# A change to a kernel

A Trainium2 kernel in Tile for eight cores. Each change is traced through the code before it is run; then its result is given, and at the end why.

## The inputs

From the reference program:

~~~python
D_MODEL = 1024
BATCH = 1
SEQ = 512
DEPTH = 2
EXPAND = 2
D_INNER = EXPAND * D_MODEL
HEAD_DIM = 64
ROPE_THETA = 500000.0
ROPE_DIM = HEAD_DIM // 4
BLOCK = 128
EPS = 1e-6
DA_WIDTH = D_INNER // 2
DA_VDIM = 2 * HEAD_DIM
DA_HEADS = DA_WIDTH // DA_VDIM
HG_WIDTH = D_INNER - DA_WIDTH
HG_EXPAND = 128
HG_HEADS = HG_WIDTH // HG_EXPAND
HG_CHUNK = 64
SW_HEADS = D_INNER // HEAD_DIM
SW_KV_HEADS = SW_HEADS // 8
SW_WINDOW = 128
N_EVEN = (DEPTH + 1) // 2
N_ODD = DEPTH // 2
EVEN_SIZES = (DA_WIDTH, DA_WIDTH, DA_WIDTH, DA_WIDTH,
              HG_WIDTH, HG_WIDTH, HG_WIDTH, HG_WIDTH, HG_WIDTH)
ODD_SIZES = (D_INNER, SW_KV_HEADS * HEAD_DIM, SW_KV_HEADS * HEAD_DIM, D_INNER)
EVEN_IN = sum(EVEN_SIZES)
ODD_IN = sum(ODD_SIZES)
kernel_name = "hybrid_diffattn_hgrn2_swa_encoder"
_drawn_inputs = setup_float32
def setup_float32(seed: int = 0) -> dict:
    key = jax.random.key(0)
    ks = jax.random.split(key, 16)
    f32 = jnp.float32
    nrm = lambda k, shp, sc: jax.random.normal(k, shp, f32) * sc
    return {
        "x": nrm(ks[0], (BATCH, SEQ, D_MODEL), 1.0),
        "norm_even": 1.0 + nrm(ks[1], (N_EVEN, D_MODEL), 0.02),
        "w_in_even": nrm(ks[2], (N_EVEN, D_MODEL, EVEN_IN), D_MODEL ** -0.5),
        "lambda_qk": nrm(ks[3], (N_EVEN, 4, HEAD_DIM), 0.1),
        "subln_w": 1.0 + nrm(ks[4], (N_EVEN, DA_VDIM), 0.02),
        "hgrn_norm_w": 1.0 + nrm(ks[5], (N_EVEN, HG_EXPAND), 0.02),
        "hgrn_lb_logits": nrm(ks[6], (2, N_EVEN, HG_WIDTH), 0.5),
        "w_out_even": nrm(ks[7], (N_EVEN, D_INNER, D_MODEL), D_INNER ** -0.5),
        "norm_odd": 1.0 + nrm(ks[8], (N_ODD, D_MODEL), 0.02),
        "w_in_odd": nrm(ks[9], (N_ODD, D_MODEL, ODD_IN), D_MODEL ** -0.5),
        "sink_logits": nrm(ks[10], (N_ODD, SW_HEADS), 0.5),
        "w_out_odd": nrm(ks[11], (N_ODD, D_INNER, D_MODEL), D_INNER ** -0.5),
        "final_norm": 1.0 + nrm(ks[12], (D_MODEL,), 0.02),
    }
def setup_float32(seed=0):
    import zlib
    import numpy as np
    out = dict(_drawn_inputs(seed))
    spreads = {}
    factors = {'norm_even': 3.165,
     'lambda_qk': 8.0,
     'subln_w': 8.0,
     'hgrn_norm_w': 6.455,
     'norm_odd': 8.0,
     'sink_logits': 8.0,
     'final_norm': 2.893}
    for name, (base, spread) in spreads.items():
        noise = np.random.default_rng([zlib.crc32(name.encode()), seed]).standard_normal(out[name].shape)
        drawn = base * np.exp(spread * noise) if base else spread * noise
        out[name] = __import__('jax').numpy.asarray(drawn.astype(out[name].dtype))
    for name, factor in factors.items():
        out[name] = (out[name] * factor).astype(out[name].dtype)
    return out
def setup_inputs():
    return {k: jnp.asarray(v).astype(jnp.bfloat16) for k, v in setup_float32(0).items()}
~~~

## The kernel

This version passes the check below. Parts that the changes do not touch are left out, as marked.

~~~python
import numpy as np
# ... lines 2 to 13 stand in the diff
EPS = 1e-6
LAM_INIT = 0.2
HLEV = (1, 2, 4, 8, 16, 32, 64)
def input_shard_spec():
    return {"w_out_even": (None, None, "hbm"), "w_out_odd": (None, None, "hbm"),
            "sink_logits": (None, ("core_a", "core_b", "hbm"))}
def _consts():
    ident = np.eye(128, dtype=np.float32)
    scat = np.zeros((3, 2, 128, 128), np.float32)
    for m, pairs in enumerate((((0, 0), (1, 64)), ((2, 0), (3, 64)), ((4, 0), (4, 64)))):
        for grp, base in pairs:
            for d in range(16):
                scat[m, 0, 16 * grp + d, base + d] = 1.0
            for d in range(8):
                scat[m, 1, 16 * grp + d + 8, base + d] = -1.0
                scat[m, 1, 16 * grp + d, base + d + 8] = 1.0
    scat = scat.transpose(2, 0, 1, 3).reshape(128, 768)
    p = np.arange(128)[:, None]
    f = np.arange(128)[None, :]
    m_prev = np.where(f >= p, 0.0, -1e30)
    m_next = np.where(f <= p, 0.0, -1e30)
# ... lines 35 to 37 left out
    S = np.zeros((128, 512), np.float32)
    for base in range(0, 80, 8):
        C[base:base + 8] = np.cos(ang) - 1.0
        S[base:base + 8] = np.sin(ang)
    ones = np.ones((128, 128), np.float32)
# ... lines 43 to 48 left out
def kernel(tc, ins, outs):
# ... lines 50 to 55 left out
    V, A, G, T = nc.vector, nc.scalar, nc.gpsimd, nc.tensor
    dma = nc.sync.dma_start
    def mm(out, lhsT, rhs, start, stop):
        T.matmul(out, lhsT, rhs, start=start, stop=stop, skip_group_check=True)
    with tc.sbuf_pool(name="sb", bufs=1) as sb, tc.sbuf_pool(name="wk", bufs=2) as wk:
# ... lines 61 to 75 left out
        w_f = sb.tile([128, 8, 128], BF, name="w_f")
        w_b = sb.tile([128, 8, 128], BF, name="w_b")
        w_q = sb.tile([128, 8, 128], BF, name="w_q")
        w_v = sb.tile([128, 8, 256], BF, name="w_v")
        w_qa = sb.tile([128, 8, 128], BF, name="w_qa")
        w_ka = sb.tile([128, 8, 128], BF, name="w_ka")
# ... lines 82 to 85 left out
        mk = sb.tile([128, 7, 128], U8, name="mk")
# ... lines 87 to 101 left out
        dma(out=xr[:], in_=x[0, bass.ds(grp * 128, 128), bass.ds(half * 512, 512)])
        wo_e = sb.tile([128, 16, 512], BF, name="wo_e")
        for c in (1, 0):
            dma(out=wo_e[:, c * 8:(c + 1) * 8, :], in_=wo1[0, c * 1024:(c + 1) * 1024, :].rearrange("(k p) c -> p k c", p=128))
        w2q = sb.tile([128, 8, 256], BF, name="w2q")
        w2k = sb.tile([128, 8, 2, 64], BF, name="w2k")
        w2g = sb.tile([128, 8, 320], BF, name="w2g")
        kvo = grp * 64
        wload(w2q[:], w2, pid * 256, 256)
        wload(w2k[:, :, 0, :], w2, kvo + 2048, 64)
        wload(w2g[:, :, 0:256], w2, pid * 256 + 2560, 256)
        wload(w2g[:, :, 256:320], w2, kvo + 2304, 64)
        sink = sb.tile([128, 4], BF, name="sink")
        dma(out=sink[:], in_=ins["sink_logits"][:, :].to_broadcast([128, 4]))
        wfin = sb.tile([128, 512], BF, name="wfin")
        dma(out=wfin[:], in_=ins["final_norm"][bass.ds(half * 512, 512)].unsqueeze(0).to_broadcast([128, 512]))
        wo_o = sb.tile([128, 16, 512], BF, name="wo_o")
        for c in range(2):
            dma(out=wo_o[:, c * 8:(c + 1) * 8, :], in_=wo2[0, c * 1024:(c + 1) * 1024, :].rearrange("(k p) c -> p k c", p=128))
        identb, m_prev, m_next = cb[:, 0:128], cb[:, 128:256], cb[:, 256:384]
# ... lines 122 to 138 stand in the diff
            def nxt(role, banks, dt=F32):
                i = rot.get(role, 0)
                rot[role] = i + 1
                return bank(banks[i % len(banks)], dt)
            pj = lambda: nxt("pj", (0, 1))
# ... lines 144 to 153 stand in the diff
            V.tensor_copy(nv[:], pv[:, 0:8])
# ... lines 155 to 191 stand in the diff
                for k in range(8):
                    mm(o[:, 0:n], hT[:, k, t * 128:(t + 1) * 128], w[:, k, 0:n], k == 0, k == 7)
# ... lines 194 to 334 stand in the diff
            V.tensor_copy(nv2[:], pv2[:, 0:6])
            V.tensor_scalar(nv2[:, 0:1], nv2[:, 0:1], 0.5 * (1.0 - LAM_INIT), None, ALU.mult)
            V.tensor_scalar(nv2[:, 1:2], nv2[:, 1:2], 0.5, None, ALU.mult)
            lprod = sb.tile([128, 2, 64], F32, name="lprod")
            lam4 = lamt[:].rearrange("p (a two) b -> p a two b", two=2)
            V.tensor_mul(lprod[:], lam4[:, :, 0, :], lam4[:, :, 1, :])
            lsum = sb.tile([128, 2], F32, name="lsum")
            V.reduce_sum(lsum[:], lprod[:], axis=AX.X)
            lexp = sb.tile([128, 2], F32, name="lexp")
            A.activation(lexp[:], lsum[:], AF.Exp)
            nlam = sb.tile([128, 1], F32, name="nlam")
            V.scalar_tensor_tensor(nlam[:], lexp[:, 1:2], -LAM_INIT, lexp[:, 0:1], ALU.add, ALU.subtract)
            G.tensor_copy(w2k[:, :, 1, :], w2k[:, :, 0, :])
            w_r2 = sb.tile([128, 8, 128], BF, name="w_r2")
            G.memset(w_r2[:, :, 80:128], 0.0)
            G.tensor_copy(w_r2[:, :, 0:64].rearrange("p k (c d) -> p k c d", c=4), w2q[:].rearrange("p k (c d) -> p k c d", c=4)[:, :, :, 0:16])
            G.tensor_copy(w_r2[:, :, 64:80], w2k[:, :, 0, 0:16])
            def dup_evac(dst, src, scale):
                s3 = src.rearrange("p (g f) -> p g f", g=4)
# ... lines 354 to 366 stand in the diff
                for t in range(4):
                    V.scalar_tensor_tensor(on[:, t, :], o_ap[:, t, :], rs_[:, t:t + 1], g2[:, t, goff:goff + 128], ALU.mult, ALU.mult)
                    T.transpose(pt_[:, t * 128:(t + 1) * 128], on[:, t, :], ident)
                oT = sb.tile([128, 8, 128], FH, name=name)
                dup_evac(oT, pt_[:, 0:512], scale)
                oR = sb.tile([128, 8, 128], FH, name=name + "r")
# ... lines 373 to 414 stand in the diff
                mm(py[:, d * 128:(d + 1) * 128], xr[:, d * 128:(d + 1) * 128], identb, False, False)
            for part, src in ((1, ohR), (0, oaR)):
                for s in range(8):
                    for d in range(4):
# ... lines 419 to 426 stand in the diff
            for d in range(4):
# ... lines 428 to 466 stand in the diff
                A.activation(vo[:, t, 0:64], o[:, 256:320], AF.Copy, scale=rso[:, t:t + 1])
                th = wk.tile([128, 256], F32, name="thg")
                A.activation(th[:], o[:, 0:256], AF.Tanh, scale=rso2[:, t:t + 1])
# ... lines 470 to 506 stand in the diff
                p_ = pT2[hh]
                po2 = nxt("o2", (0, 1))
                for b in range(4):
                    k0_, k1_ = win[b]
                    for k in range(k0_, k1_):
                        qo = (b - win[k][0]) * 128
                        mm(po2[:, b * 66:(b + 1) * 66], p_[:, k, qo:qo + 128], vo[:, k, :], k == k0_, k == k1_ - 1)
                es = wk.tile([128, 4], F32, name="es")
                A.activation(es[:], nm2[hh][:], AF.Exp, scale=0.125, bias=sinkf[:, hh:hh + 1])
                pov = po2[:, 0:264].rearrange("p (b v) -> p b v", b=4)
                sm = wk.tile([128, 4], F32, name="sm")
                V.tensor_tensor(sm[:], pov[:, :, 64], es[:], ALU.add)
# ... lines 519 to 528 stand in the diff
                for b in range(4):
                    T.transpose(pt_[:, b * 128:(b + 1) * 128], ob[j][:, b, :], ident)
                o2T = sb.tile([128, 8, 128], FH, name=f"o2T{j}")
                dup_evac(o2T, pt_[:, 0:512], one1[:, 0:1])
# ... lines 533 to 581 stand in the diff
~~~

## The check

Each version is built for the chip and then run in the instruction-level simulator with its race detector on. The run must end, and the outputs must be finite and agree with the reference within bounds. A version can fail by a data race, a semaphore race, a deadlock, NaN or inf, wrong values, a read of memory that it has not written, or a refusal by the build. The simulator fills memory that was never written with NaN and refuses most reads of bytes that still belong to an earlier tile. Tile gives a tile its slot at its first write; tiles of one tag take their slots in the order in which the code first writes them, while other ready work may be reordered; a deadlock over slots is found when the kernel is built.

## Change 1, to the kernel above

~~~diff
--- before.py
+++ after.py
@@ -2,12 +2,14 @@
 import ml_dtypes
 from concourse import mybir
 import concourse.bass as bass
-from concourse.kernels.custom_comms.mesh import tile_mesh_allgather_device, tile_mesh_alltoall_device
+from concourse.kernels.custom_comms.mesh import tile_mesh_alltoall_device
 RG = [list(range(8))]
 BF = mybir.dt.bfloat16
 FH = mybir.dt.float16
 F32 = mybir.dt.float32
 U8 = mybir.dt.uint8
+I32 = mybir.dt.int32
+ENG = {mybir.EngineType.PE, mybir.EngineType.Activation, mybir.EngineType.DVE, mybir.EngineType.Pool}
 AF = mybir.ActivationFunctionType
 ALU = mybir.AluOpType
 AX = mybir.AxisListType
@@ -122,17 +124,28 @@
         ident, ones = ch[:, 0:128], ch[:, 128:256]
         scat = lambda m, r: ch[:, 256 + (2 * m + r) * 128:384 + (2 * m + r) * 128]
         Ct, St = ch[:, 1024:1536], ch[:, 1536:2048]
-        nhalf = sb.tile([128, 8], F32, name="nhalf")
-        V.memset(nhalf[:], -0.5)
+        scr = sb.tile([128, 512], BF, name="scr")
+        V.memset(scr[:], 0.0)
         ones32 = sb.tile([128, 128], F32, name="ones32")
         V.memset(ones32[:], 1.0)
-        scr = sb.tile([128, 512], BF, name="scr")
-        V.memset(scr[:], 0.0)
         def rstd_of(out, ss, scale, n):
-            t_ = wk.tile([128, 8], F32, name="rs_t")
-            V.tensor_scalar(t_[:, 0:n], ss, scale, EPS, ALU.mult, ALU.add)
-            G.tensor_tensor(out, t_[:, 0:n], nhalf[:, 0:n], ALU.pow)
-        with tc.psum_pool(name="psA", bufs=1) as psp:
+            u = wk.tile([128, 8], F32, name="rs_u")[:, 0:n]
+            w = wk.tile([128, 8], F32, name="rs_w")[:, 0:n]
+            y = wk.tile([128, 8], F32, name="rs_y")[:, 0:n]
+            V.tensor_scalar(u, ss, scale, EPS, ALU.mult, ALU.add)
+            V.tensor_scalar(w.bitcast(I32), u.bitcast(I32), 1, None, ALU.logical_shift_right)
+            V.tensor_scalar(y.bitcast(I32), w.bitcast(I32), -1, 0x5F3759DF, ALU.mult, ALU.add)
+            for i in range(3):
+                V.scalar_tensor_tensor(w, y, -0.5, u, ALU.mult, ALU.mult)
+                V.tensor_mul(w, w, y)
+                V.scalar_tensor_tensor(out if i == 2 else y, w, 1.5, y, ALU.add, ALU.mult)
+        def gather(pairs):
+            with tc.collective(replica_groups=RG, shared_outs=[o for o, _ in pairs], sems=len(pairs)) as cc:
+                for (o, i), sem in zip(pairs, cc.sems):
+                    cc.remote_dma_broadcast_einops(o, i, remote_sem=sem, repeat="R p f -> S p R f")
+                for (o, i), sem in zip(pairs, cc.sems):
+                    cc.wait_inc(sem, 16, acquire=[o])
+        with tc.psum_pool(name="psA", bufs=1) as psp, tc.manual_schedule(engines=ENG):
             def bank(i, dt=F32):
                 return psp.tile([128, 512] if dt == F32 else [128, 1024], dt, name=f"b{i}", tag=f"b{i}", bufs=1)
             rot = {}
@@ -144,10 +157,24 @@
             tp = lambda dt: nxt("t", (2,), dt)
             hp = lambda: nxt("h", (3, 4))
             sp_ = lambda: nxt("S", (5, 6))
-            op_ = lambda: nxt("o", (7,))
-            pw = hp()
-            for i in range(5):
-                mm(pw[:], scr[:, 0:128], scr[:], True, True)
+            def warm(n):
+                pw = nxt("w", (7,))
+                for i in range(n):
+                    mm(pw[:], scr[:, 0:128], scr[:], True, True)
+            warm(5)
+            w_r = sb.tile([128, 8, 128], BF, name="w_r")
+            G.memset(w_r[:, :, 64:128], 0.0)
+            qz = sb.tile([128, 2, 512], FH, name="qz")
+            G.memset(qz[64:128, 0, :], 0.0)
+            G.memset(qz[0:64, 1, :], 0.0)
+            qz2 = [sb.tile([128, 2, 512], FH, name=f"qz2{j}") for j in range(2)]
+            for j in range(2):
+                G.memset(qz2[j][64:128, 0, :], 0.0)
+                G.memset(qz2[j][0:64, 1, :], 0.0)
+            vo = sb.tile([128, 4, 66], FH, name="vo")
+            G.memset(vo[:, :, 64:66], 1.0)
+            one1 = sb.tile([128, 1], F32, name="one1")
+            G.memset(one1[:], 1.0)
             pv = tp(BF)
             T.transpose(pv[:, 0:8], vec[0:8, :], identb[0:8, 0:8])
             nv = sb.tile([128, 8], F32, name="nv")
@@ -155,37 +182,29 @@
             hT = sb.tile([128, 8, 512], FH, name="hT", tag="hT")
             ssx = sb.tile([128, 4], F32, name="ssx")
             for t in range(4):
-                pt = bank((2, 7, 5, 6)[t], BF)
+                pt = bank((5, 6, 3, 4)[t], BF)
                 for k in range(8):
                     T.transpose(pt[:, k * 128:(k + 1) * 128], xs[t][:, k * 128:(k + 1) * 128], identb)
                 ts = slice(t * 128, (t + 1) * 128)
-                V.tensor_tensor(hT[:, 0:5, ts], pt[:, 0:640].rearrange("p (k c) -> p k c", k=5),
-                                nv[:, 0:5].unsqueeze(2).to_broadcast([128, 5, 128]), ALU.mult)
-                for k in range(5, 8):
-                    A.activation(hT[:, k, ts], pt[:, k * 128:(k + 1) * 128], AF.Copy, scale=nv[:, k:k + 1])
-            for t in range(4):
                 junk = wk.tile([128, 1024], BF, name="junk")
                 A.activation(junk[:], xs[t], AF.Square, accum_out=ssx[:, t:t + 1])
+                V.tensor_tensor(hT[:, 0:7, ts], pt[:, 0:896].rearrange("p (k c) -> p k c", k=7),
+                                nv[:, 0:7].unsqueeze(2).to_broadcast([128, 7, 128]), ALU.mult)
+                A.activation(hT[:, 7, ts], pt[:, 896:1024], AF.Copy, scale=nv[:, 7:8])
             rsx = sb.tile([128, 4], F32, name="rsx")
             rstd_of(rsx[:], ssx[:], 1.0 / 1024, 4)
-            def bcast_tok(r, name):
+            def diag_tok(r):
                 dgt = sb.tile([128, 4, 128], F32, name="dgt", tag="dgt")
-                for t in range(4):
-                    V.tensor_scalar(dgt[:, t, :], identb, r[:, t:t + 1], None, ALU.mult)
-                return dgt
-            dg = bcast_tok(rsx, "rbc")
-            prb = op_()
-            mm(prb[:], ones32[:], dg[:].rearrange("p t c -> p (t c)"), True, True)
-            rbc = sb.tile([128, 512], F32, name="rbc")
-            A.activation(rbc[:], prb[:], AF.Copy)
+                V.tensor_tensor(dgt[:], identb.unsqueeze(1).to_broadcast([128, 4, 128]), r.unsqueeze(2).to_broadcast([128, 4, 128]), ALU.mult)
+                return dgt[:].rearrange("p t c -> p (t c)")
+            dg = diag_tok(rsx[:])
             rsh = sb.tile([128, 4], F32, name="rshx")
             V.tensor_scalar(rsh[:], rsx[:], 0.5, None, ALU.mult)
-            rs8 = sb.tile([128, 4], F32, name="rs8")
-            V.tensor_scalar(rs8[:], rsx[:], 0.125, None, ALU.mult)
-            def proj_cols(w):
+            hk = lambda k: hT[:, k, :]
+            def proj_cols(w_k, h_k, last=True):
                 o = pj()
                 for k in range(8):
-                    mm(o[:], w[:, k, :], hT[:, k, :], k == 0, k == 7)
+                    mm(o[:], w_k(k), h_k(k), k == 0, last and k == 7)
                 return o
             def proj_tok(w, t, n):
                 o = pj()
@@ -194,141 +213,191 @@
                 return o
             QQ = sb.tile([128, 2, 512], FH, name="QQ")
             KK = sb.tile([128, 2, 512], FH, name="KK")
-            Tl = {}
-            h = 1
-            while h <= 256:
-                Tl[h] = sb.tile([128, 3, 512 // h], F32, name=f"T{h}")
-                h *= 2
-            def gate(w, tplane, kplane):
-                z = proj_cols(w)
-                zn = wk.tile([128, 512], F32, name="zn")
+            Tl = {1 << i: sb.tile([128, 2, 512 >> i], F32, name=f"T{1 << i}") for i in range(9)}
+            zf = proj_cols(lambda k: w_f[:, k, :], hk)
+            zb = proj_cols(lambda k: w_b[:, k, :], hk)
+            prb = bank(7)
+            mm(prb[:], ones32[:], dg, True, True)
+            rbc = sb.tile([128, 512], F32, name="rbc")
+            A.activation(rbc[:], prb[:], AF.Copy)
+            def znorm(z):
+                zn = sb.tile([128, 512], F32, name="zn", tag="zn", bufs=3)
                 V.tensor_tensor(zn[:], z[:], rbc[:], ALU.mult)
-                th_ = wk.tile([128, 512], F32, name="th")
+                th_ = sb.tile([128, 512], F32, name="th", tag="th", bufs=3)
                 A.activation(th_[:], zn[:], AF.Tanh, scale=0.5)
-                V.tensor_scalar(Tl[1][:, tplane, :], th_[:], 0.5, 0.5, ALU.mult, ALU.add)
-                V.tensor_scalar(KK[:, kplane, :], th_[:], -0.5, 0.5, ALU.mult, ALU.add)
-            gate(w_f, 1, 0)
-            gate(w_b, 0, 1)
-            G.tensor_copy(Tl[1][:, 2, :], Tl[1][:, 0, :])
-            zq = proj_cols(w_q)
-            zqn = wk.tile([128, 512], F32, name="zn")
-            V.tensor_tensor(zqn[:], zq[:], rbc[:], ALU.mult)
-            thq = wk.tile([128, 512], F32, name="th")
-            A.activation(thq[:], zqn[:], AF.Tanh, scale=0.5)
+                return zn, th_
+            _, thf = znorm(zf)
+            _, thb = znorm(zb)
+            G.tensor_copy(w_r[:, :, 0:32].rearrange("p k (c d) -> p k c d", c=2), w_qa[:].rearrange("p k (c d) -> p k c d", c=2)[:, :, :, 0:16])
+            G.tensor_copy(w_r[:, :, 32:64].rearrange("p k (c d) -> p k c d", c=2), w_ka[:].rearrange("p k (c d) -> p k c d", c=2)[:, :, :, 0:16])
+            zq = proj_cols(lambda k: w_q[:, k, :], hk)
+            pr = proj_cols(lambda k: w_r[:, k, :], hk)
+            V.tensor_scalar(Tl[1][:, 1, :], thf[:], 0.5, 0.5, ALU.mult, ALU.add)
+            V.tensor_scalar(KK[:, 0, :], thf[:], -0.5, 0.5, ALU.mult, ALU.add)
+            zqn, thq = znorm(zq)
+            V.tensor_scalar(Tl[1][:, 0, :], thb[:], 0.5, 0.5, ALU.mult, ALU.add)
+            A.activation(KK[:, 1, :], thb[:], AF.Copy, scale=-0.5, bias=0.5)
             q2 = sb.tile([128, 512], FH, name="q2")
             V.scalar_tensor_tensor(q2[:], thq[:], 1.0, zqn[:], ALU.add, ALU.mult)
+            V.tensor_mul(QQ[:, 1, :], q2[:], Tl[1][:, 1, :])
+            G.tensor_mul(QQ[:, 0, :], q2[:], Tl[1][:, 0, :])
             k0 = sb.tile([128, 512], FH, name="k0")
-            G.tensor_add(k0[:], KK[:, 0, :], KK[:, 1, :])
-            V.tensor_mul(QQ[:], q2[:].unsqueeze(1).to_broadcast([128, 2, 512]), Tl[1][:, 0:2, :])
-            def pair(tl, n, h):
+            V.tensor_tensor(k0[:], KK[:, 0, :], KK[:, 1, :], ALU.add)
+            def next_totals(h):
+                tv = Tl[h][:].rearrange("p a (b two) -> p a b two", two=2)
+                V.tensor_tensor(Tl[2 * h][:], tv[:, :, :, 0], tv[:, :, :, 1], ALU.mult)
+            next_totals(1)
+            ra = sb.tile([128, 512], FH, name="ra", tag="ra")
+            rb = sb.tile([128, 512], FH, name="rb", tag="rb")
+            V.tensor_tensor(ra[:], pr[:], Ct, ALU.mult)
+            V.tensor_tensor(rb[:], pr[:], St, ALU.mult)
+            def add_rope(o, m, ra_, rb_):
+                mm(o[:], scat(m, 0), ra_[:], False, False)
+                mm(o[:], scat(m, 1), rb_[:], False, True)
+            def halves(ap, h):
+                return ap.rearrange("p (b two h) -> p b two h", two=2, h=h)
+            def pair(tl, h):
                 a = tl[:]
-                return bass.AP(a.tensor, a.offset, [list(a.ap[0]), [2 * h, n // (2 * h)], [512 + h, 2], [1, h]])
-            def tsel(tl, base, nb, h):
+                return bass.AP(a.tensor, a.offset, [list(a.ap[0]), [2 * h, 256 // h], [512 + h, 2], [1, h]])
+            def tsel(tl, nb, h):
                 a = tl[:]
-                return bass.AP(a.tensor, a.offset + base, [list(a.ap[0]), [2, nb // 2], [nb - 1, 2], [0, h]])
+                return bass.AP(a.tensor, a.offset + 1, [list(a.ap[0]), [2, nb // 2], [nb - 1, 2], [0, h]])
             Ad = sb.tile([128, 4, 128], FH, name="Ad")
             Ao = sb.tile([128, 4, 512], FH, name="Ao")
-            pd = hp()
-            for c in range(4):
-                mm(pd[:, c * 128:(c + 1) * 128], k0[:, c * 128:(c + 1) * 128], q2[:, c * 128:(c + 1) * 128], True, True)
-            A.activation(Ad[:].rearrange("p c t -> p (c t)"), pd[:], AF.Copy)
-            pend = None
-            h = 1
-            li = 0
-            while h <= 256:
+            lev = {}
+            def diag_mm():
+                pd = hp()
+                for c in range(4):
+                    mm(pd[:, c * 128:(c + 1) * 128], k0[:, c * 128:(c + 1) * 128], q2[:, c * 128:(c + 1) * 128], True, True)
+                A.activation(Ad[:].rearrange("p c t -> p (c t)"), pd[:], AF.Copy)
+            def level_mm(i):
+                h = 1 << i
                 if h <= 64:
                     pl = hp()
+                    lev[i] = pl
                     for c in range(4):
                         cs = slice(c * 128, (c + 1) * 128)
-                        oc = pl[:, cs].rearrange("p (b two h) -> p b two h", two=2, h=h)
-                        qb = QQ[:, 0, cs].rearrange("p (b two h) -> p b two h", two=2, h=h)
-                        qf = QQ[:, 1, cs].rearrange("p (b two h) -> p b two h", two=2, h=h)
+                        oc, qb, qf = halves(pl[:, cs], h), halves(QQ[:, 0, cs], h), halves(QQ[:, 1, cs], h)
                         mm(oc[:, :, 1, :], KK[:, 0, cs], qf[:, :, 1, :], True, True)
                         mm(oc[:, :, 0, :], KK[:, 1, cs], qb[:, :, 0, :], True, True)
-                    cur = (li, pl)
-                    li += 1
-                else:
-                    cur = None
-                    n = h
-                    for b0 in range(0, 512, 2 * h):
-                        for s2 in range(b0, b0 + 2 * h, 256):
-                            pl = hp()
-                            for s in (s2, s2 + 128):
-                                c = s // 128
-                                left = s < b0 + h
-                                t0 = b0 + h if left else b0
-                                o0 = (s - s2) // 128 * 256
-                                mm(pl[:, o0:o0 + n], KK[:, 0 if left else 1, s:s + 128], QQ[:, 1 if left else 0, t0:t0 + n], True, True)
-                            for s in (s2, s2 + 128):
-                                c = s // 128
-                                left = s < b0 + h
-                                t0 = b0 + h if left else b0
-                                o0 = (s - s2) // 128 * 256
-                                A.activation(Ao[:, c, t0:t0 + n], pl[:, o0:o0 + n], AF.Copy)
-                if pend is not None:
-                    V.copy_predicated(Ad[:], mk[:, pend[0]:pend[0] + 1, :].to_broadcast([128, 4, 128]), pend[1][:].rearrange("p (c t) -> p c t", c=4))
-                pend = cur
-                if h < 256:
-                    nb = 512 // h
-                    qv, kv = pair(QQ, 512, h), pair(KK, 512, h)
-                    V.tensor_tensor(qv, qv, tsel(Tl[h], 1, nb, h), ALU.mult)
-                    V.tensor_tensor(kv, kv, tsel(Tl[h], nb + 1, nb, h), ALU.mult)
-                    tv = Tl[h][:].rearrange("p a (b two) -> p a b two", two=2)
-                    G.tensor_tensor(Tl[2 * h][:], tv[:, :, :, 0], tv[:, :, :, 1], ALU.mult)
-                h *= 2
-            def rope_rows(w, h_k):
-                o = pj()
-                for k in range(8):
-                    mm(o[:], w[:, k, :], h_k(k), k == 0, k == 7)
-                ra = sb.tile([128, 512], FH, name="ra", tag="ra")
-                rb = sb.tile([128, 512], FH, name="rb", tag="rb")
-                V.tensor_tensor(ra[:], o[:], Ct, ALU.mult)
-                V.tensor_tensor(rb[:], o[:], St, ALU.mult)
-                return ra, rb
-            def proj_rope(w_k, h_k, m, rr):
-                o = pj()
-                for k in range(8):
-                    mm(o[:], w_k(k), h_k(k), k == 0, False)
-                mm(o[:], scat(m, 0), rr[0][:], False, False)
-                mm(o[:], scat(m, 1), rr[1][:], False, True)
-                return o
-            def fill_q(qz, o, rb_):
-                V.tensor_tensor(qz[0:64, 0, :], o[0:64, :], rb_[0:64, :], ALU.mult)
-                V.tensor_tensor(qz[64:128, 1, :], o[64:128, :], rb_[64:128, :], ALU.mult)
-            def fill_k(kz, o, rb_):
-                V.tensor_tensor(kz[:, 0, :], o[:], rb_[:], ALU.mult)
-                G.tensor_copy(kz[:, 1, :], kz[:, 0, :])
-                G.memset(kz[64:65, 0, :], 1.0)
-                G.memset(kz[0:1, 1, :], 1.0)
-            def neg_max_row(pm, nm16, qz, c):
+                    return
+                n = h
+                for b0 in range(0, 512, 2 * h):
+                    for s2 in range(b0, b0 + 2 * h, 256):
+                        pl = hp()
+                        todo = []
+                        for s in (s2, s2 + 128):
+                            left = s < b0 + h
+                            t0 = b0 + h if left else b0
+                            o0 = (s - s2) // 128 * 256
+                            mm(pl[:, o0:o0 + n], KK[:, 0 if left else 1, s:s + 128], QQ[:, 1 if left else 0, t0:t0 + n], True, True)
+                            todo.append((s // 128, t0, o0))
+                        for c, t0, o0 in todo:
+                            A.activation(Ao[:, c, t0:t0 + n], pl[:, o0:o0 + n], AF.Copy)
+            def merge(i):
+                V.copy_predicated(Ad[:], mk[:, i:i + 1, :].to_broadcast([128, 4, 128]), lev[i][:].rearrange("p (c t) -> p c t", c=4))
+            def update(i):
+                h = 1 << i
+                nb = 512 // h
+                qv = pair(QQ, h)
+                V.tensor_tensor(qv, qv, tsel(Tl[h], nb, h), ALU.mult)
+                t4 = Tl[h][:].rearrange("p a (b two) -> p a b two", two=2)
+                for plane, side, tf in ((0, 0, t4[:, 1, :, 1]), (1, 1, t4[:, 0, :, 0])):
+                    kv = halves(KK[:, plane, :], h)[:, :, side, :]
+                    G.tensor_tensor(kv, kv, tf.unsqueeze(2).to_broadcast([128, nb // 2, h]), ALU.mult)
+            kz = sb.tile([128, 2, 512], FH, name="kz")
+            vh = sb.tile([128, 4, 128], FH, name="vh")
+            va = sb.tile([128, 4, 128], FH, name="va")
+            g2 = sb.tile([128, 4, 256], FH, name="g2")
+            nm16 = [sb.tile([128, 4], FH, name=f"nm16{c}") for c in range(2)]
+            pm = {}
+            def fill_q(qz_, o, rb_):
+                V.tensor_tensor(qz_[0:64, 0, :], o[0:64, :], rb_[0:64, :], ALU.mult)
+                V.tensor_tensor(qz_[64:128, 1, :], o[64:128, :], rb_[64:128, :], ALU.mult)
+            def fill_k(kz_, o, rb_):
+                V.tensor_tensor(kz_[:, 0, :], o[:], rb_[:], ALU.mult)
+                A.activation(kz_[:, 1, :], kz_[:, 0, :], AF.Copy)
+                G.memset(kz_[64:65, 0, :], 1.0)
+                G.memset(kz_[0:1, 1, :], 1.0)
+            def neg_max_row(pm_, nm, qz_, c):
                 r = 64 * (1 - c)
                 for b in range(4):
-                    mm(pm[r:r + 1, b * 128:(b + 1) * 128], nm16[:, b:b + 1], ident, True, True)
-                A.activation(qz[r:r + 1, c, :], pm[r:r + 1, :], AF.Copy)
-            hk = lambda k: hT[:, k, :]
-            w_r = sb.tile([128, 8, 128], BF, name="w_r")
-            G.memset(w_r[:, :, 64:128], 0.0)
-            G.tensor_copy(w_r[:, :, 0:32].rearrange("p k (c d) -> p k c d", c=2), w_qa[:].rearrange("p k (c d) -> p k c d", c=2)[:, :, :, 0:16])
-            G.tensor_copy(w_r[:, :, 32:64].rearrange("p k (c d) -> p k c d", c=2), w_ka[:].rearrange("p k (c d) -> p k c d", c=2)[:, :, :, 0:16])
-            qz = sb.tile([128, 2, 512], FH, name="qz")
-            G.memset(qz[64:128, 0, :], 0.0)
-            G.memset(qz[0:64, 1, :], 0.0)
-            kz = sb.tile([128, 2, 512], FH, name="kz")
-            rr = rope_rows(w_r, hk)
-            fill_q(qz, proj_rope(lambda k: w_qa[:, k, :], hk, 0, rr), rbc)
-            fill_k(kz, proj_rope(lambda k: w_ka[:, k, :], hk, 1, rr), rbc)
-            vh = sb.tile([128, 4, 128], FH, name="vh")
-            va = sb.tile([128, 4, 128], FH, name="va")
-            for t in range(4):
+                    mm(pm_[r:r + 1, b * 128:(b + 1) * 128], nm[:, b:b + 1], ident, True, True)
+                A.activation(qz_[r:r + 1, c, :], pm_[r:r + 1, :], AF.Copy)
+            def vproj(t):
                 o = proj_tok(w_v, t, 256)
                 A.activation(vh[:, t, :], o[:, 0:128], AF.Copy, scale=rsh[:, t:t + 1])
                 A.activation(va[:, t, :], o[:, 128:256], AF.Copy, scale=rsx[:, t:t + 1])
-            g2 = sb.tile([128, 4, 256], FH, name="g2")
-            for t in range(4):
+            def gproj(t):
                 o = proj_tok(w_g, t, 256)
                 th = wk.tile([128, 256], F32, name="thg")
                 A.activation(th[:], o[:, 0:256], AF.Tanh, scale=rsh[:, t:t + 1])
                 V.scalar_tensor_tensor(g2[:, t, :], th[:], 1.0, o[:, 0:256], ALU.add, ALU.mult)
+            def da_max(c, bs):
+                for b in bs:
+                    s_ = sp_()
+                    mm(s_[:], qz[:, c, b * 128:(b + 1) * 128], kz[:, c, :], True, True)
+                    V.tensor_reduce(nm16[c][:, b:b + 1], s_[:], AX.X, ALU.max, negate=True)
+            pT = [sb.tile([128, 4, 512], FH, name=f"pT{c}") for c in range(2)]
+            def da_exp(c):
+                for k in range(4):
+                    s_ = sp_()
+                    mm(s_[:], kz[:, c, k * 128:(k + 1) * 128], qz[:, c, :], True, True)
+                    A.activation(pT[c][:, k, :], s_[:], AF.Exp, scale=0.125)
+            diag_mm()
+            level_mm(0)
+            pq = proj_cols(lambda k: w_qa[:, k, :], hk, False)
+            add_rope(pq, 0, ra, rb)
+            update(0)
+            next_totals(2)
+            level_mm(1)
+            merge(0)
+            pk = proj_cols(lambda k: w_ka[:, k, :], hk, False)
+            add_rope(pk, 1, ra, rb)
+            update(1)
+            fill_q(qz, pq, rbc)
+            next_totals(4)
+            level_mm(2)
+            merge(1)
+            update(2)
+            vproj(0)
+            vproj(1)
+            fill_k(kz, pk, rbc)
+            next_totals(8)
+            level_mm(3)
+            merge(2)
+            update(3)
+            vproj(2)
+            vproj(3)
+            next_totals(16)
+            level_mm(4)
+            merge(3)
+            update(4)
+            next_totals(32)
+            next_totals(64)
+            next_totals(128)
+            da_max(0, (0, 1))
+            gproj(0)
+            level_mm(5)
+            merge(4)
+            update(5)
+            da_max(0, (2, 3))
+            pm = bank(7)
+            neg_max_row(pm, nm16[0], qz, 0)
+            gproj(1)
+            level_mm(6)
+            merge(5)
+            update(6)
+            da_max(1, (0, 1))
+            gproj(2)
+            level_mm(7)
+            merge(6)
+            update(7)
+            da_max(1, (2, 3))
+            gproj(3)
+            neg_max_row(pm, nm16[1], qz, 1)
+            level_mm(8)
+            da_exp(0)
             pv2 = tp(BF)
             T.transpose(pv2[:, 0:6], vec2[0:6, :], identb[0:6, 0:6])
             nv2 = sb.tile([128, 6], F32, name="nv2")
@@ -354,13 +423,12 @@
                 d4 = dst[:].rearrange("p (g a) f -> p g a f", a=2)
                 A.activation(d4[:, :, 0, :], s3, AF.Copy, scale=scale)
                 V.tensor_scalar(d4[:, :, 1, :], s3, scale, None, ALU.mult)
-            def head_out(o_ap, goff, scale, name):
-                ssq = wk.tile([128, 4], F32, name="ssq")
+            def square_sum(dst, src):
                 jk = wk.tile([128, 128], BF, name="jk")
-                for t in range(4):
-                    A.activation(jk[:], o_ap[:, t, :], AF.Square, accum_out=ssq[:, t:t + 1])
+                A.activation(jk[:], src, AF.Square, accum_out=dst)
+            def head_out(o_ap, ssq, goff, scale, name):
                 rs_ = wk.tile([128, 4], F32, name="rsh")
-                rstd_of(rs_[:], ssq[:], 1.0 / 128, 4)
+                rstd_of(rs_[:], ssq, 1.0 / 128, 4)
                 V.tensor_mul(rs_[:], rs_[:], rsx[:])
                 on = wk.tile([128, 4, 128], FH, name="on")
                 pt_ = tp(FH)
@@ -373,42 +441,37 @@
                 tile_mesh_alltoall_device(tc, oR[:], oT[:], replica_groups=RG)
                 return oR
             po = hp()
+            ssqh = sb.tile([128, 4], F32, name="ssqh")
             for b in range(4):
                 for c in range(4):
                     lhs = Ad[:, c, :] if b == c else Ao[:, c, b * 128:(b + 1) * 128]
                     mm(po[:, b * 128:(b + 1) * 128], lhs, vh[:, c, :], c == 0, c == 3)
-            ohR = head_out(po[:].rearrange("p (t v) -> p t v", t=4), 128, nv2[:, 1:2], "oh")
+                square_sum(ssqh[:, b:b + 1], po[:, b * 128:(b + 1) * 128])
+            da_exp(1)
+            ohR = head_out(po[:].rearrange("p (t v) -> p t v", t=4), ssqh[:], 128, nv2[:, 1:2], "oh")
             psum_o = [bank(0), bank(1)]
-            pm = op_()
-            psm = hp()
+            psm = bank(7)
             for c in range(2):
-                nm16 = sb.tile([128, 4], FH, name=f"nm16{c}")
-                for b in range(4):
-                    s_ = sp_()
-                    mm(s_[:], qz[:, c, b * 128:(b + 1) * 128], kz[:, c, :], True, True)
-                    V.tensor_reduce(nm16[:, b:b + 1], s_[:], AX.X, ALU.max, negate=True)
-                neg_max_row(pm, nm16, qz, c)
-            for c in range(2):
-                pT = sb.tile([128, 4, 512], FH, name=f"pT{c}")
-                for k in range(4):
-                    s_ = sp_()
-                    mm(s_[:], kz[:, c, k * 128:(k + 1) * 128], qz[:, c, :], True, True)
-                    A.activation(pT[:, k, :], s_[:], AF.Exp, scale=0.125)
                 for b in range(4):
                     for k in range(4):
-                        mm(psum_o[c][:, b * 128:(b + 1) * 128], pT[:, k, b * 128:(b + 1) * 128], va[:, k, :], k == 0, k == 3)
+                        mm(psm[:, c * 4 + b:c * 4 + b + 1], pT[c][:, k, b * 128:(b + 1) * 128], ones[:, 0:1], k == 0, k == 3)
+            for b in range(4):
+                for c in range(2):
                     for k in range(4):
-                        mm(psm[:, c * 4 + b:c * 4 + b + 1], pT[:, k, b * 128:(b + 1) * 128], ones[:, 0:1], k == 0, k == 3)
+                        mm(psum_o[c][:, b * 128:(b + 1) * 128], pT[c][:, k, b * 128:(b + 1) * 128], va[:, k, :], k == 0, k == 3)
             rec = sb.tile([128, 8], F32, name="rec")
-            V.reciprocal(rec[:, 4:8], psm[:, 4:8])
+            V.reciprocal(rec[:], psm[:, 0:8])
             V.tensor_scalar(rec[:, 4:8], rec[:, 4:8], nlam[:, 0:1], None, ALU.mult)
-            V.reciprocal(rec[:, 0:4], psm[:, 0:4])
             oda = sb.tile([128, 4, 128], F32, name="oda")
+            ssqa = sb.tile([128, 4], F32, name="ssqa")
             for b in range(4):
                 t1 = wk.tile([128, 128], F32, name="t1")
                 A.activation(t1[:], psum_o[1][:, b * 128:(b + 1) * 128], AF.Copy, scale=rec[:, 4 + b:5 + b])
                 V.scalar_tensor_tensor(oda[:, b, :], psum_o[0][:, b * 128:(b + 1) * 128], rec[:, b:b + 1], t1[:], ALU.mult, ALU.add)
-            oaR = head_out(oda[:], 0, nv2[:, 0:1], "oa")
+                if b > 0:
+                    square_sum(ssqa[:, b - 1:b], oda[:, b - 1, :])
+            square_sum(ssqa[:, 3:4], oda[:, 3, :])
+            oaR = head_out(oda[:], ssqa[:], 0, nv2[:, 0:1], "oa")
             py = hp()
             mm(py[:], scr[:, 0:128], scr[:], True, False)
             for d in range(4):
@@ -419,8 +482,6 @@
                         mm(py[:, d * 128:(d + 1) * 128], wo_e[:, part * 8 + s, d * 128:(d + 1) * 128], src[:, s, :], False, part == 0 and s == 7)
             x1w = sb.tile([128, 4, 128], FH, name="x1w")
             V.tensor_tensor(x1w[:], py[:].rearrange("p (d f) -> p d f", d=4), nv2[:, 2:6].unsqueeze(2).to_broadcast([128, 4, 128]), ALU.mult)
-            x1a = sb.tile([128, 8, 512], FH, name="x1a", tag="hT")
-            tile_mesh_allgather_device(tc, x1a[:], x1w[:].rearrange("p d f -> p (d f)"), "R p f -> S p R f", replica_groups=RG)
             sq = sb.tile([128, 512], BF, name="sq")
             A.activation(sq[:], py[:], AF.Square)
             pss = tp(F32)
@@ -428,39 +489,48 @@
                 mm(pss[:, 0:1], sq[:, d * 128:(d + 1) * 128], ones[:, 0:1], d == 0, d == 3)
             ssl = sb.tile([128, 1], F32, name="ssl")
             V.tensor_copy(ssl[:], pss[:, 0:1])
+            x1a = sb.tile([128, 8, 512], FH, name="x1a", tag="hT")
             ssa = sb.tile([128, 8, 1], F32, name="ssa")
-            tile_mesh_allgather_device(tc, ssa[:], ssl[:], "R p f -> S p R f", replica_groups=RG)
+            gather([(x1a[:], x1w[:].rearrange("p d f -> p (d f)")), (ssa[:], ssl[:])])
             x1u = sb.tile([128, 512], FH, name="x1u")
             A.activation(x1u[:], py[:], AF.Copy)
+            warm(14)
             x1v = x1a[:].rearrange("p (g a) (d f) -> p a d g f", a=2, d=4)
             xk = lambda k: x1v[:, k // 4, k % 4, :, :]
-            rr2 = rope_rows(w_r2, xk)
+            nsink8 = sb.tile([128, 4], F32, name="nsink8")
+            V.tensor_scalar(nsink8[:], sink[:], -8.0, None, ALU.mult)
+            sinkf = sb.tile([128, 4], F32, name="sinkf")
+            V.tensor_scalar(sinkf[:], sink[:], 1.0, None, ALU.mult)
             sst = sb.tile([128, 4], F32, name="sst")
             V.reduce_sum(sst[:], ssa[:].rearrange("p (g a) o -> p g (a o)", a=2), axis=AX.X)
             rso = sb.tile([128, 4], F32, name="rso")
             rstd_of(rso[:], sst[:], 1.0 / 1024, 4)
+            dg2 = diag_tok(rso[:])
             rso2 = sb.tile([128, 4], F32, name="rso2")
             V.tensor_scalar(rso2[:], rso[:], 0.5, None, ALU.mult)
-            nsink8 = sb.tile([128, 4], F32, name="nsink8")
-            V.tensor_scalar(nsink8[:], sink[:], -8.0, None, ALU.mult)
-            dg2 = bcast_tok(rso, "rbc2")
-            prb2 = op_()
-            mm(prb2[:], ones32[:], dg2[:].rearrange("p t c -> p (t c)"), True, True)
+            pj = lambda: nxt("pj2", (0, 1, 2))
+            pr2 = proj_cols(lambda k: w_r2[:, k, :], xk)
+            w2k_ = w2k[:].rearrange("p k a c -> p k (a c)")
+            pk2 = proj_cols(lambda k: w2k_[:, k, :], xk, False)
+            prb2 = bank(7)
+            mm(prb2[:], ones32[:], dg2, True, True)
             rbc2 = sb.tile([128, 512], F32, name="rbc2")
             A.activation(rbc2[:], prb2[:], AF.Copy)
-            qz2 = [sb.tile([128, 2, 512], FH, name=f"qz2{j}") for j in range(2)]
-            for j in range(2):
-                G.memset(qz2[j][64:128, 0, :], 0.0)
-                G.memset(qz2[j][0:64, 1, :], 0.0)
+            ra2 = sb.tile([128, 512], FH, name="ra2", tag="ra")
+            rb2 = sb.tile([128, 512], FH, name="rb2", tag="rb")
+            V.tensor_tensor(ra2[:], pr2[:], Ct, ALU.mult)
+            V.tensor_tensor(rb2[:], pr2[:], St, ALU.mult)
             kz2 = sb.tile([128, 2, 512], FH, name="kz2")
-            w2k_ = w2k[:].rearrange("p k a c -> p k (a c)")
-            fill_k(kz2, proj_rope(lambda k: w2k_[:, k, :], xk, 2, rr2), rbc2)
-            for j in range(2):
-                fill_q(qz2[j], proj_rope(lambda k: w2q[:, k, j * 128:(j + 1) * 128], xk, j, rr2), rbc2)
+            pq2 = [None, None]
+            pq2[0] = proj_cols(lambda k: w2q[:, k, 0:128], xk, False)
+            add_rope(pk2, 2, ra2, rb2)
+            fill_k(kz2, pk2, rbc2)
+            add_rope(pq2[0], 0, ra2, rb2)
+            fill_q(qz2[0], pq2[0], rbc2)
+            pq2[1] = proj_cols(lambda k: w2q[:, k, 128:256], xk, False)
+            add_rope(pq2[1], 1, ra2, rb2)
             go = sb.tile([128, 4, 256], FH, name="go")
-            vo = sb.tile([128, 4, 66], FH, name="vo")
-            G.memset(vo[:, :, 64:66], 1.0)
-            for t in range(4):
+            def gproj2(t):
                 o = pj()
                 for k in range(8):
                     mm(o[:, 0:320], x1a[:, 2 * t + k // 4, (k % 4) * 128:(k % 4 + 1) * 128], w2g[:, k, :], k == 0, k == 7)
@@ -470,37 +540,33 @@
                 V.scalar_tensor_tensor(go[:, t, :], th[:], 1.0, o[:, 0:256], ALU.add, ALU.mult)
             win = [(max(0, b - 1), min(4, b + 2)) for b in range(4)]
             nm2 = [sb.tile([128, 4], FH, name=f"nm2{hh}") for hh in range(4)]
-            def row_max(hh):
+            s2p = lambda: nxt("S2", (5, 6, 3))
+            def scores(b, lhsT, rhs):
+                k0_, k1_ = win[b]
+                n = (k1_ - k0_) * 128
+                s_ = s2p()
+                mm(s_[:, 0:n], lhsT, rhs[:, k0_ * 128:k1_ * 128], True, False)
+                if b > 0:
+                    mm(s_[:, 0:128], identb, m_prev, False, b == 3)
+                if b < 3:
+                    mm(s_[:, n - 128:n], identb, m_next, False, True)
+                return s_, n
+            mxs = [sb.tile([128, 4], F32, name=f"mx{hh}") for hh in range(4)]
+            def row_max(hh, bs):
                 j, c = hh // 2, hh % 2
-                mx = wk.tile([128, 4], F32, name="mx")
-                for b in range(4):
-                    k0_, k1_ = win[b]
-                    n = (k1_ - k0_) * 128
-                    s_ = nxt("S2", (5, 6, 7))
-                    mm(s_[:, 0:n], qz2[j][:, c, b * 128:(b + 1) * 128], kz2[:, c, k0_ * 128:k1_ * 128], True, False)
-                    if b > 0:
-                        mm(s_[:, 0:128], identb, m_prev, False, b == 3)
-                    if b < 3:
-                        mm(s_[:, n - 128:n], identb, m_next, False, True)
-                    V.tensor_reduce(mx[:, b:b + 1], s_[:, 0:n], AX.X, ALU.max, negate=True)
-                V.tensor_scalar(nm2[hh][:], mx[:], nsink8[:, hh:hh + 1], None, ALU.min)
-                pm = nxt("pm2", (4,))
-                neg_max_row(pm, nm2[hh], qz2[j], c)
-            pT2 = {}
+                for b in bs:
+                    s_, n = scores(b, qz2[j][:, c, b * 128:(b + 1) * 128], kz2[:, c, :])
+                    V.tensor_reduce(mxs[hh][:, b:b + 1], s_[:, 0:n], AX.X, ALU.max, negate=True)
+            def max_rows(hh):
+                V.tensor_scalar(nm2[hh][:], mxs[hh][:], nsink8[:, hh:hh + 1], None, ALU.min)
+                pm_ = nxt("pm2", (4,))
+                neg_max_row(pm_, nm2[hh], qz2[hh // 2], hh % 2)
+            pT2 = [sb.tile([128, 4, 384], FH, name=f"pT2{hh}") for hh in range(4)]
             def exps(hh):
                 j, c = hh // 2, hh % 2
-                p_ = sb.tile([128, 4, 384], FH, name="pT2", tag=f"pT2{hh % 2}")
-                pT2[hh] = p_
                 for k in range(4):
-                    q0, q1 = win[k]
-                    n = (q1 - q0) * 128
-                    s_ = nxt("S2", (5, 6, 7))
-                    mm(s_[:, 0:n], kz2[:, c, k * 128:(k + 1) * 128], qz2[j][:, c, q0 * 128:q1 * 128], True, False)
-                    if k > 0:
-                        mm(s_[:, 0:128], identb, m_prev, False, k == 3)
-                    if k < 3:
-                        mm(s_[:, n - 128:n], identb, m_next, False, True)
-                    A.activation(p_[:, k, 0:n], s_[:, 0:n], AF.Exp, scale=0.125)
+                    s_, n = scores(k, kz2[:, c, k * 128:(k + 1) * 128], qz2[j][:, c, :])
+                    A.activation(pT2[hh][:, k, 0:n], s_[:, 0:n], AF.Exp, scale=0.125)
             ob = [sb.tile([128, 4, 128], FH, name=f"ob{j}") for j in range(2)]
             def head2(hh):
                 j, c = hh // 2, hh % 2
@@ -519,10 +585,9 @@
                 rc = wk.tile([128, 4], F32, name="rc")
                 V.reciprocal(rc[:], sm[:])
                 V.tensor_mul(rc[:], rc[:], rso2[:])
-                for b in range(4):
-                    V.scalar_tensor_tensor(ob[j][:, b, c * 64:(c + 1) * 64], pov[:, b, 0:64], rc[:, b:b + 1], go[:, b, hh * 64:(hh + 1) * 64], ALU.mult, ALU.mult)
-            sinkf = sb.tile([128, 4], F32, name="sinkf")
-            V.tensor_scalar(sinkf[:], sink[:], 1.0, None, ALU.mult)
+                gr = wk.tile([128, 4, 64], FH, name="gr")
+                V.tensor_tensor(gr[:], pov[:, :, 0:64], rc[:].unsqueeze(2).to_broadcast([128, 4, 64]), ALU.mult)
+                V.tensor_tensor(ob[j][:, :, c * 64:(c + 1) * 64], gr[:], go[:, :, hh * 64:(hh + 1) * 64], ALU.mult)
             o2R = []
             def send(j):
                 pt_ = tp(FH)
@@ -533,49 +598,59 @@
                 r_ = sb.tile([128, 8, 128], FH, name=f"o2R{j}")
                 tile_mesh_alltoall_device(tc, r_[:], o2T[:], replica_groups=RG)
                 o2R.append(r_)
-            one1 = sb.tile([128, 1], F32, name="one1")
-            G.memset(one1[:], 1.0)
-            row_max(0)
-            row_max(1)
+            row_max(0, (0, 1))
+            gproj2(0)
+            row_max(0, (2, 3))
+            gproj2(1)
+            max_rows(0)
+            row_max(1, (0, 1))
+            fill_q(qz2[1], pq2[1], rbc2)
+            gproj2(2)
+            row_max(1, (2, 3))
+            gproj2(3)
+            max_rows(1)
             exps(0)
-            row_max(2)
+            row_max(2, (0, 1, 2, 3))
+            max_rows(2)
             exps(1)
             head2(0)
-            row_max(3)
+            row_max(3, (0, 1, 2, 3))
+            max_rows(3)
             head2(1)
+            exps(2)
             send(0)
-            exps(2)
+            head2(2)
             exps(3)
-            head2(2)
-            head2(3)
-            send(1)
-            pf = bank(3)
+            pf = bank(7)
             mm(pf[:], scr[:, 0:128], scr[:], True, False)
             for d in range(4):
                 mm(pf[:, d * 128:(d + 1) * 128], x1u[:, d * 128:(d + 1) * 128], ident, False, False)
-            for j in range(2):
+            def final_mm(j):
                 for s in range(8):
                     mm(pf[:], o2R[j][:, s, :], wo_o[:, 2 * s + j, :], False, j == 1 and s == 7)
+            head2(3)
+            send(1)
+            final_mm(0)
+            final_mm(1)
             fin = sb.tile([128, 512], FH, name="fin")
             V.tensor_tensor(fin[:], pf[:], wfin[:], ALU.mult)
             jf = sb.tile([128, 512], BF, name="jf")
             sf = sb.tile([128, 1], F32, name="sf")
             A.activation(jf[:], pf[:], AF.Square, accum_out=sf[:])
             sfa = sb.tile([128, 8, 1], F32, name="sfa")
-            tile_mesh_allgather_device(tc, sfa[:], sf[:], "R p f -> S p R f", replica_groups=RG)
             fall = sb.tile([128, 8, 512], FH, name="fall", tag="hT")
-            tile_mesh_allgather_device(tc, fall[:], fin[:], "R p f -> S p R f", replica_groups=RG)
+            gather([(sfa[:], sf[:]), (fall[:], fin[:])])
             sft = sb.tile([128, 4], F32, name="sft")
             V.reduce_sum(sft[:], sfa[:].rearrange("p (g a) o -> p g (a o)", a=2), axis=AX.X)
             rf = sb.tile([128, 4], F32, name="rf")
             rstd_of(rf[:], sft[:], 1.0 / 1024, 4)
             res = sb.tile([128, 4, 1024], BF, name="res", tag="xs")
-            for g in range(4):
+            ov = outs[0][0].rearrange("(g p) c -> p g c", p=128)
+            for g in (3, 0, 1, 2):
                 src = fall[:, 2 * g:2 * g + 2, :].rearrange("p a f -> p (a f)")
-                if g % 2 == 0:
+                if g < 3:
                     V.tensor_scalar(res[:, g, :], src, rf[:, g:g + 1], None, ALU.mult)
                 else:
                     A.activation(res[:, g, :], src, AF.Copy, scale=rf[:, g:g + 1])
-            ov = outs[0][0].rearrange("(g p) c -> p g c", p=128)
             for hf in range(2):
                 dma(out=ov[:, hf * 2:hf * 2 + 2, :], in_=res[:, hf * 2:hf * 2 + 2, :])
~~~

### Trace

1. The hunks in order:
- Imports: `I32` and `ENG` added, allgather import dropped.
- Setup: `nhalf` gone; `rstd_of` becomes an integer seed plus Newton steps; `gather` added; `psA` scope gains `manual_schedule`.
- Prologue: `op_` gives way to `warm` (bank 7); memsets of `w_r`, `qz`, `qz2`, `vo`, `one1` move early.
- Norm: `pt` on banks 5,6,3,4; `diag_tok`.
- Gates: `Tl` has 2 planes instead of 3; `zn`/`th` have bufs 3; the level loop is split into `level_mm`, `merge`, `update`, `next_totals`, interleaved with projections and maxima.
- Heads: `square_sum`; `psm` on bank 7; split `oda` sums.
- Odd layer: paired `gather`, `pj2` on (0,1,2), `scores` on (5,6,3), four `pT2`, `gr`, `pf` on bank 7.
- Tail: paired gather, new order of `res`.

2. `rstd_of`. Does integer work in fp32 spoil the seed? For u = 1.0 the bits are 0x3F800000, shifted to 0x1FC00000. The Trainium skill (DVE operands) says shifts are exact on raw bits, while ordinary integer arithmetic is fp32, exact only below 2^24. 0x5F3759DF minus 0x1FC00000 is near 2^30, so rounding moves the seed by some tens of low bits, a relative error around 1e-5 against the seed's own 3 percent. The steps compute w = -0.5·y·u, w·y, then (w+1.5)·y: the reciprocal-root iteration. Three from 3 percent reach fp32 accuracy. The sign bit of u is clear because `ss` is a sum of squares and EPS is positive, and the subtraction stays positive. The last trip writes `out` from `y`; all operands are written first.

3. Two-plane `Tl`. Does any read still want plane 2? The old K factor used base nb+1: offset 2b+1+nb (plane 1, odd) for side 0, and 2nb+2b (plane 2, a copy of plane 0, even) for side 1. The new pairs are `t4[:, 1, :, 1]` for plane 0 side 0 and `t4[:, 0, :, 0]` for plane 1 side 1: equal. For Q, base 1 gives 1+2b (plane 0 odd) and nb+2b (plane 1 even), inside two planes. At h=1, nb=512, the largest offset is 512+510=1022 of 1024. At h=128, nb=4: 4+2=6 of 8. Match.

4. Level order. `Tl[2]` is made before `update(0)`, `next_totals(2)` makes T4 before `update(2)`, 4→8 before `update(3)`, 8→16 before `update(4)`, and 16, 32, 64, 128 are called before `update(5)`. Every `level_mm(i+1)` follows `update(i)`; `k0` is formed before `update(0)`. Merges 0..6 run in order after `diag_mm`. The Pool writes of `KK` are SBUF only; Tile orders them against PE reads.

5. `pj` slots, (0,1). zf 0, zb 1, zq 0, pr 1, pq 0, pk 1, vproj(0) 0, vproj(1) 1. But `fill_k(kz, pk, rbc)` is written after `vproj(1)`. Does PE wait for ever? PE stops at vproj(1)'s first matmul until `pk` is released. Its only reader is the Vector multiply in `fill_k`. Ahead of it on Vector are `next_totals(4)`, `merge(1)`, and the Q part of `update(2)`; these need only levels 1 and 2, already issued on PE. The ScalarE reads of vproj(1) come before the `kz` copy on ScalarE, not before the Vector multiply. With per-engine order the edge is PE→Vector only: no cycle, a stall. Whether manual scheduling demands more than per-engine order is not printed.

6. `hp` slots, (3,4). diag 3, level 0 4, 1→3, 2→4, 3→3, 4→4, 5→3, 6→4. Level 7 takes two tiles: 3, then 4, while `merge(6)`, reader of bank 4, follows. Vector ahead of `merge(6)` holds `update(6)`, two reduces of `da_max(1,(0,1))` and the gproj(2) product, all fed by PE work issued before level 7. Again no cycle. Level 8 takes 3 and 4, `po` 3, `py` 4; ScalarE copies precede each.

7. Banks 5, 6, 7 and 2. `sp_` follows the evacuated `pt`. Bank 7: warm, prb, pm, psm, warm, prb2, pf. Both `neg_max_row` calls on pm precede psm, and rows 64 and 0 are each written before being read. `pf` is the last user, so its open group is not cleared.

8. `pj2`: pr2 0, pk2 1, pq2[0] 2, pq2[1] 0, gproj2(0) 1, gproj2(1) 2, then `fill_q(qz2[1], ...)`, gproj2(2) 0, gproj2(3) 1. Every prior tile is read first. `head2` uses 0 and 1 afterwards. `pk2` stays open while pq2[0] starts in another bank, so `first_mm`, which clears only its own bank by the Trainium skill (PSUM), leaves it intact.

9. `square_sum` reads `po` block b while PE writes block b+1 of the same bank. Is that a collision? Both accesses are in one PSUM tile, where Tile serialises a same-bank pair of engines. The start flag at b+1 clears bits, not finished data.

10. Fills. `qz` halves: zeros in [64:128, 0] and [0:64, 1], values in the rest, row 64 or 0 replaced after that plane's maxima. `fill_k` copies plane 0 to plane 1 on ScalarE before Pool writes the one in row 64; the WAR is tracked. `vo` columns 64:66 are ones from the start and columns 0:64 come from four `gproj2` calls before `head2(0)`. `fill_q(qz2[1])` precedes `row_max(2)`.

11. `scores`: b=0 n=256 with m_next at 0 columns 128:256; b=1 n=384 with masks at 0:128 and 256:384; b=3 n=256, only m_prev, stop set. Same as the old bodies. Four `pT2` add 6 KiB, `zn`/`th` 4 KiB, `Tl` returns 4 KiB: small growth. `gr` reads one PSUM and one SBUF operand: legal.

12. `gather`: one semaphore per output, wait of 16, `acquire` on each. `x1w` and `ssl` are both written before it. `x1a` takes tag hT after gproj(3), `fall` after gproj2(3); peers' readiness rests on `shared_outs`. How much each sender increments is not printed. Separate semaphores keep the two transfers from filling each other's count.

13. Tail: `res` 3 on ScalarE and 0, 1, 2 on Vector; the output DMAs cover 0:2 and 2:4. All are written.

14. No fault is established. The riskiest accesses are the slot waits of `vproj(1)` and `level_mm(7)`, closed by the Vector lines `V.tensor_tensor(kz_[:, 0, :], o[:], rb_[:], ALU.mult)` and `merge(6)`, neither of which depends on the stalled PE work. The residual risk is the unseen collective count and manual ordering. The forecast is a pass.

Verdict before the run: it passes the check (chance of passing: 77 in 100).

### Result

The version passed the check.

## Why change 1 passed

A near version deadlocked:

~~~text
concourse.bass_interp.DeadlockException: Deadlock detected!
Tile b1_1107 (needed by I-1108, InstMatmult from kernel.py::61) is waiting for a slot of tag 'b1' (without tag= or offset=, a tile's tag is its name) of pool 'psA' (bufs=1); all of that tag's slots are held by b1_1050.
If the tiles on a line above must be live at the same time, raise bufs= for their tag or give some of them another tag.
Core 0, ins I-1109, InstMatmult from kernel.py::61 deadlocked waiting for instruction I-1108, InstMatmult from kernel.py::61 to start in instruction I-1109
[cut]
~~~

From that version to this one:

~~~diff
--- before.py
+++ after.py
@@ -509,4 +509,5 @@
             rso2 = sb.tile([128, 4], F32, name="rso2")
             V.tensor_scalar(rso2[:], rso[:], 0.5, None, ALU.mult)
+            pj = lambda: nxt("pj2", (0, 1, 2))
             pr2 = proj_cols(lambda k: w_r2[:, k, :], xk)
             w2k_ = w2k[:].rearrange("p k a c -> p k (a c)")
@@ -604,6 +605,6 @@
             max_rows(0)
             row_max(1, (0, 1))
+            fill_q(qz2[1], pq2[1], rbc2)
             gproj2(2)
-            fill_q(qz2[1], pq2[1], rbc2)
             row_max(1, (2, 3))
             gproj2(3)
~~~

The tightest place is the odd layer's projection tiles. With `pj2` on (0, 1, 2), `pr2` takes bank 0, `pk2` 1, `pq2[0]` 2, `pq2[1]` 0, and `gproj2(0)` to `gproj2(3)` take 1, 2, 0, 1. `pq2[1]` therefore holds bank 0 until `gproj2(2)` asks for it, and `fill_q(qz2[1], pq2[1], rbc2)`, its last reader, now stands just before that call. Nothing ahead of that read on Vector needs `gproj2(2)`.

In the near version `pj` still alternated over (0, 1). After 14 earlier calls `pr2` took bank 0, `pk2` 1, `pq2[0]` 0, `pq2[1]` 1, `gproj2(0)` 0 and `gproj2(1)` 1. The read of `pq2[1]` came after `gproj2(2)`. So `gproj2(1)`'s matmul waited for tag 'b1', whose only slot `pq2[1]` held. The `fill_q` that frees it sat on Vector behind `gproj2(1)`'s own product `V.scalar_tensor_tensor(go[:, t, :], ...)`. The message fits: if tiles and instructions share one running number, as `b1_1107` and I-1108 suggest, then counting on from `pq2[1]`'s tile at 1050 through the printed code puts `gproj2(1)`'s tile at 1107 and its first matmul at I-1108.

The rule, from the message and the code: with `bufs=1` a tile gets its slot only when the holder's last access, read or write, has run, and that access may not stand in order behind work that needs the new tile. Three banks with the old `fill_q` position would make `gproj2(2)` wait likewise; not run.

On a chip. No chip run of this version is shown, and a pass in the simulator leaves that open.

The trace in hindsight. Step 8 decided it: its bank list and the place of `fill_q` recount correctly, though "Every prior tile is read first" does not walk the Vector queue. Step 14 named `vproj(1)` and `level_mm(7)` as riskiest; the near version broke instead at the odd layer's slots, which step 8 had closed. The waits in steps 5 and 6 are real but acyclic: the Vector multiply on `pk` and `merge(6)` have nothing ahead of them that needs the stalled matmul. Step 5 left the manual scheduler's rule open; the pass settles that this order builds. Step 12 left the sender's count open: each sender adds 2, so eight give the 16 of `cc.wait_inc(sem, 16, acquire=[o])`.

To carry over. When projections are reordered over single-slot PSUM tags in a manually scheduled kernel, list the bank of each tile and check that the holder's last read stands, on its engine's queue, before any work that needs the next tile of that bank.
